# A change to a kernel

A Trainium2 kernel in Tile. Each change is traced through the code before it is run; then its result is given, and at the end why.

## The inputs

From the reference program:

~~~python
D_MODEL = 1024
BATCH = 1
SEQ = 2048
DEPTH = 1
N_Q_HEADS = 16
N_KV_HEADS = 2
HEAD_DIM = 64
Q_GROUP = N_Q_HEADS // N_KV_HEADS
ATTN_WIDTH = N_Q_HEADS * HEAD_DIM
KV_WIDTH = N_KV_HEADS * HEAD_DIM
WINDOW = 128
BLOCK = 128
NEG_INF = -1e30
NUM_BUCKETS = 32
MAX_DISTANCE = 128
POOL_WINDOWS = (2, 4, 8, 16)
N_POOL_GROUPS = 4
POOL_WIDTH = D_MODEL
POOL_GROUP_WIDTH = POOL_WIDTH // N_POOL_GROUPS
DEEPNORM_ALPHA = (2 * DEPTH) ** 0.25
DEEPNORM_BETA = (8 * DEPTH) ** -0.25
LN_EPS = 1e-5
SPLITS = (ATTN_WIDTH, KV_WIDTH, KV_WIDTH, ATTN_WIDTH, POOL_WIDTH, POOL_WIDTH, D_MODEL, D_MODEL)
IN_WIDTH = sum(SPLITS)
kernel_name = "hybrid_swa_sink_pool_deepnorm_adaln"
_drawn_inputs = setup_inputs
def setup_inputs(seed: int = 0) -> dict:
    key = jax.random.key(seed)
    ks = jax.random.split(key, 16)
    f32 = jnp.float32
    n = lambda k, shape: jax.random.normal(k, shape, f32)
    return {
        "x": n(ks[0], (BATCH, SEQ, D_MODEL)),
        "c": n(ks[1], (BATCH, D_MODEL)),
        "rel_bias": 0.5 * n(ks[2], (NUM_BUCKETS, N_Q_HEADS)),
        "w_ada": 0.1 * D_MODEL ** -0.5 * n(ks[3], (DEPTH, D_MODEL, 3 * D_MODEL)),
        "b_ada": 0.01 * n(ks[4], (DEPTH, 3 * D_MODEL)),
        "w_in": D_MODEL ** -0.5 * n(ks[5], (DEPTH, D_MODEL, IN_WIDTH)),
        "sinks": n(ks[6], (DEPTH, N_Q_HEADS)),
        "w_pool_mix": POOL_GROUP_WIDTH ** -0.5 * n(ks[7], (DEPTH, N_POOL_GROUPS, POOL_GROUP_WIDTH, POOL_GROUP_WIDTH)),
        "pool_scale": 1.0 + 0.1 * n(ks[8], (DEPTH, POOL_WIDTH)),
        "w_attn_proj": DEEPNORM_BETA * ATTN_WIDTH ** -0.5 * n(ks[9], (DEPTH, ATTN_WIDTH, D_MODEL)),
        "w_pool_proj": DEEPNORM_BETA * POOL_WIDTH ** -0.5 * n(ks[10], (DEPTH, POOL_WIDTH, D_MODEL)),
        "w_out": DEEPNORM_BETA * D_MODEL ** -0.5 * n(ks[11], (DEPTH, D_MODEL, D_MODEL)),
        "ln_gain": 1.0 + 0.02 * n(ks[12], (DEPTH, D_MODEL)),
        "ln_bias": 0.02 * n(ks[13], (DEPTH, D_MODEL)),
    }
def setup_inputs(seed=0):
    import zlib
    import numpy as np
    out = dict(_drawn_inputs(seed))
    spreads = {}
    factors = {'c': 4.439,
     'rel_bias': 8.0,
     'w_ada': 4.447,
     'b_ada': 8.0,
     'sinks': 8.0,
     'pool_scale': 7.063,
     'w_attn_proj': 3.191,
     'ln_gain': 2.89,
     'ln_bias': 2.747}
    for name, (base, spread) in spreads.items():
        noise = np.random.default_rng([zlib.crc32(name.encode()), seed]).standard_normal(out[name].shape)
        drawn = base * np.exp(spread * noise) if base else spread * noise
        out[name] = __import__('jax').numpy.asarray(drawn.astype(out[name].dtype))
    for name, factor in factors.items():
        out[name] = (out[name] * factor).astype(out[name].dtype)
    return out
~~~

## The kernel

This version passes the check below. Parts that the changes do not touch are left out, as marked.

~~~python
import math
from contextlib import ExitStack
import numpy as np
import concourse.bass as bass
import concourse.tile as tile
from concourse import mybir
from concourse.masks import make_identity
from concourse._compat import with_exitstack
F32 = mybir.dt.float32
F32R = mybir.dt.float32r
AF = mybir.ActivationFunctionType
ALU = mybir.AluOpType
PSUM = bass.MemoryType.PSUM
DRAM = bass.MemoryType.DRAM
P = 128
D = 1024
S = 2048
KT = D // P
CH = 512
NCH = S // CH
NB = CH // P
HEADS = 16
HD = 64
# ... lines 24 to 28 left out
EPS = 1e-5
POOL_W = (2, 4, 8, 16)
ET = 384
TQ, TK, TV, TAG, TPG, TMA, TMP = 0, 8, 9, 10, 18, 26, 34
# ... lines 33 to 40 left out
class Ordered:
    def __init__(self, tc, engine):
        self.tc, self.engine = tc, engine
    def __getattr__(self, name):
        op = getattr(self.engine, name)
        return lambda *args, **kw: self.tc.keep_in_program_order(op(*args, **kw))
@with_exitstack
def kernel_body(
    ctx: ExitStack,
    tc: tile.TileContext,
    xt: bass.AP,
# ... lines 52 to 58 left out
    win: bass.AP,
    wpt: bass.AP,
    sinks: bass.AP,
    mix: bass.AP,
    pscale: bass.AP,
    wap: bass.AP,
    wpp: bass.AP,
    wout: bass.AP,
    gain: bass.AP,
    lnb: bass.AP,
    out: bass.AP,
):
    nc = tc.nc
    pe, act, dve, pool, sp = (Ordered(tc, e) for e in (nc.tensor, nc.scalar, nc.vector, nc.gpsimd, nc.sync))
# ... lines 73 to 78 stand in the diff
    ident = cp.tile([P, P], F32, name="ident")
    mod = cp.tile([P, 24], F32, name="mod")
    nsink = cp.tile([P, HEADS], F32, name="nsink")
    psc = cp.tile([P, KT], F32, name="psc")
    carry = cp.tile([P, KT, 16], F32, name="carry")
# ... lines 84 to 90 stand in the diff
    e_rep = dp.tile([P, HEADS, ET], F32, name="e_rep")
    gate_d = dp.tile([KT, P], F32, name="gate_d")
    set_names = ("B11", "T1", "T2", "B21", "T3", "B22", "T4", "B12")
    def set_store(name):
        return {n: dp.tile([2, P, 2, CH], F32, name=f"{name}_{n}") for n in set_names}
    u_d = [set_store(f"u{s}") for s in range(2)]
# ... lines 97 to 99 left out
    gates_d = {n: dp.tile([2, KT, 2, P, CH], F32, name=f"{n}_d") for n in ("ag", "pg", "ma", "mp")}
    y_d = dp.tile([S // P, P, KT, P], F32, name="y_d")
    def as32(ap):
        return ap.bitcast(F32)
    def low(engine, dst, src, hi):
        engine.tensor_tensor(dst, src, as32(hi), ALU.subtract)
    def mm(*args, **kw):
        pe.matmul(*args, **kw)
    def mm3(acc, whi, wlo, uhi, ulo, start, stop, **kw):
        mm(acc, whi, uhi, start=start, stop=False, **kw)
        mm(acc, whi, ulo, start=False, stop=False, **kw)
        mm(acc, wlo, uhi, start=False, stop=stop, **kw)
    def bank(tag="mm"):
        return ps.tile([P, CH], F32, tag=tag, bufs={"mm": 4, "lg": 2, "pt": 1, "pv": 1}[tag], name=tag)
    class Pools:
        def __init__(self, name, **bufs):
# ... lines 116 to 131 stand in the diff
            return self.c(name, tag="p")
        def a(self, name):
            return self.c(name, tag="a")
    def split_set(name, i, src, n=1, eng=None):
        a, d = eng or (nc.scalar, nc.vector)
        t = sets[name]
        dst = t[:, i : i + n]
        hi, lo = dst[:, :, 0, :], dst[:, :, 1, :]
        if n == 1:
            hi, lo = t[:, i, 0, :], t[:, i, 1, :]
        a.copy(hi, src)
        low(d, lo, src, hi)
    def build(ph, name, half, store, source=None, eng=None):
        r = ph.raw()
# ... lines 146 to 152 stand in the diff
        put(store, "B12", i, b12)
        put(store, "B21", i, b21)
        put(store, "B22", i, b22)
        nc.gpsimd.tensor_tensor(b12, b12, b11, ALU.subtract)
        put(store, "T1", i, b12)
        nc.gpsimd.tensor_tensor(b22, b22, b12, ALU.subtract)
        put(store, "T2", i, b22)
        nc.gpsimd.tensor_tensor(b21, b21, b22, ALU.subtract)
        put(store, "T4", i, b21)
        nc.gpsimd.tensor_tensor(b11, b22, b11, ALU.subtract)
        put(store, "T3", i, b11)
    class Quad:
        def __init__(self, srcs, consume, number=None, made=False):
# ... lines 166 to 172 stand in the diff
            return r
        def first(self, ph):
            if self.made:
                return self.made_pair(ph, 0)
            r2, p = ph.raw(), ph.raw()
            nc.sync.dma_start(r2, self.srcs[1])
            nc.sync.dma_start(p[:, 0:CH], self.srcs[0][:, 0:CH])
            nc.gpsimd.tensor_tensor(p[:, CH:], r2[:, 0:CH], r2[:, CH:], ALU.add)
            self.keep(0, p)
            return p
        def second(self, ph):
            if self.made:
                return self.made_pair(ph, 1)
            r2, p, self.p3 = ph.raw(), ph.raw(), ph.raw()
            a11 = ph.a("a11")
            nc.sync.dma_start(a11, self.srcs[0][:, 0:CH])
            nc.sync.dma_start(r2, self.srcs[1])
            nc.sync.dma_start(p[:, CH:], self.srcs[0][:, CH:])
            nc.gpsimd.tensor_tensor(self.p3[:, 0:CH], a11, r2[:, 0:CH], ALU.subtract)
            nc.gpsimd.tensor_tensor(p[:, 0:CH], r2[:, CH:], self.p3[:, 0:CH], ALU.subtract)
            nc.gpsimd.tensor_tensor(self.p3[:, CH:], p[:, CH:], p[:, 0:CH], ALU.subtract)
            self.keep(1, p)
            self.keep(2, self.p3)
            return p
        def third(self, ph):
            return self.made_pair(ph, 2) if self.made else self.p3
        def fourth(self, ph):
            r = ph.a("a22")
            nc.sync.dma_start(r, self.srcs[1][:, CH:])
            return r
    def pair_split(ph, raw, tiles=None):
        hi, lo = tiles or (ph.split(), ph.split())
        nc.scalar.copy(hi, raw)
        low(nc.vector, lo, raw, hi)
        return [(hi[:, x * CH : (x + 1) * CH], lo[:, x * CH : (x + 1) * CH]) for x in range(2)]
# ... lines 208 to 213 left out
    def product(acc, w, name, first=False, i0=0, i1=4):
        t = sets[name]
        hi, lo = w
        for i in range(i0, i1):
            cols = slice(i * P, (i + 1) * P)
            mm3(
                acc,
                hi[:, cols],
                lo[:, cols],
                t[:, i, 0, :],
                t[:, i, 1, :],
                first and i == 0,
                i == 3,
                skip_group_check=True,
            )
    def front(ph, q, tick):
        w = pair_split(ph, q.first(ph))
        a, b = bank(), bank()
        product(a, w[0], "B11", True)
        tick()
        product(b, w[1], "T1", True)
        tick()
        return a, b
# ... lines 237 to 269 left out
    def ring(ph, groups, opened, hooks, after):
# ... lines 271 to 277 left out
        for gi, grp in enumerate(groups):
            pos[:] = [gi, 0]
            back(ph, grp, opened, tick)
            if gi + 1 < len(groups):
                opened = [front(ph, q, tick) for q in groups[gi + 1]]
        return after(tick) if after else None
    PLAN = (
        (0, "B11", 0), (1, "B11", 1), (2, "T1", 0), (4, "T1", 1), (5, "T2", 0), (6, "T2", 1), (8, "B21", 0),
        (9, "B21", 1), (11, "T3", 0), (12, "T3", 1), (14, "B22", 0), (15, "B22", 1), (17, "T4", 0), (18, "T4", 1),
    )
    def planned(hooks, ph, store, last, skip=()):
        for p, name, half in PLAN:
# ... lines 290 to 292 left out
            hooks.setdefault(key, []).append(lambda name=name, half=half: build(ph, name, half, store))
        return hooks
    def kv_quad(ph, s):
        vts = []
        def consume(ph, mi, t, src):
            if mi == 0:
                take_k(s, t, src)
            else:
                vt = ph.c("vt")
                nc.scalar.copy(vt, src)
                vts.append((t, vt))
        def turn():
            if s > 0:
# ... lines 306 to 313 stand in the diff
            if kind == "silu":
# ... lines 315 to 322 stand in the diff
        def consume(ph, mi, t, src):
            k = m + mi
            g = ph.c("ga")
            nc.sync.dma_start(g, gates_d["ma"][s, k, t])
# ... lines 327 to 333 stand in the diff
            nc.sync.dma_start(g, gates_d["mp"][s, m + mi, t])
            nc.vector.tensor_tensor(g, src, g, ALU.mult)
# ... lines 336 to 369 stand in the diff
        for b in range(NB):
            pe.transpose(vtp[:, b].rearrange("p a d -> p (a d)"), vt[:, b * P : (b + 1) * P], ident)
        dst = vv[:, 1 + NB * t : 1 + NB * (t + 1)]
        nc.scalar.copy(dst[:, :, :, 0:HD], vtp)
        for kv in range(2):
            low(nc.vector, dst[:, :, kv, HD:], vtp[:, :, kv, :], dst[:, :, kv, 0:HD])
    def take_k(s, t, kp):
        if s > 0 and t == 0:
            nc.vector.tensor_copy(kk[:, :, :, 0:P], kk[:, :, :, 2 * CH :])
        c0 = P + t * CH
        for kv in range(2):
            src = kp[kv * HD : kv * HD + HD, :]
            for half in (kv, 1 - kv):
                dst = kk[half * HD : half * HD + HD, kv, :, c0 : c0 + CH]
                nc.scalar.copy(dst[:, 0, :], src)
                low(nc.vector, dst[:, 1, :], src, kk[kv * HD : kv * HD + HD, kv, 0, c0 : c0 + CH])
    def bias_rows(ph):
        rel = ph.t.tile([HEADS, BUCKETS], F32, tag="c", bufs=ph.bufs["c"], name="rel")
        nc.scalar.dma_start(rel, relT)
        et = ph.t.tile([HEADS, ET], F32, tag="c", bufs=ph.bufs["c"], name="et")
        nc.gpsimd.memset(et, BIG)
        bk = buckets()
        for b in range(BUCKETS):
            ds = np.nonzero(bk == b)[0]
            if len(ds) == 0:
                continue
            lo_t, hi_t = 255 - int(ds[-1]), 255 - int(ds[0])
            n = hi_t - lo_t + 1
            assert n == len(ds)
            nc.gpsimd.tensor_scalar(
                et[:, lo_t : hi_t + 1], rel[:, b : b + 1].to_broadcast([HEADS, n]), -1.0, None, ALU.mult
            )
        nc.gpsimd.dma_start(e_d, et)
    def spread_bias(j):
        nc.scalar.dma_start(e_rep[:, 2 * j : 2 * j + 2, :], e_d[2 * j : 2 * j + 2, :].partition_broadcast(P))
    def projection(us):
        acc = bank()
        def part(w, k0, k1):
            hi, lo = w
            for k in range(k0, k1):
                u = us[k // 4][:, k % 4]
                cols = slice(k * P, (k + 1) * P)
                mm3(acc, hi[:, cols], lo[:, cols], u[:, 0, :], u[:, 1, :], k == 0, k == KT - 1)
        return acc, part
    def moving_u():
        return (sets["B11"], sets["B21"]), (sets["T2"], sets["B22"])
    def first_q(ph, tick):
        raw, hi, lo = ph.raw(), ph.split(), ph.split()
        nc.sync.dma_start(raw, win[TQ])
        nc.scalar.copy(hi, raw)
        low(nc.vector, lo, raw, hi)
        accs = []
        for us in moving_u():
            acc, part = projection(us)
            part((hi, lo), 0, KT)
            accs.append(acc)
        return accs
    def attention(ph, s, q0, nxt):
        tp = ph.t
# ... lines 429 to 435 stand in the diff
            hi, lo = ph.split(), ph.split()
            if kind == "mix":
                src = wmix_d[m].rearrange("p s k d -> p s (k d)")
                nc.sync.dma_start(as32(hi), src[:, 0])
                nc.sync.dma_start(as32(lo), src[:, 1])
                return None, hi, lo
            raw = ph.raw()
            nc.sync.dma_start(raw, win[TQ + m])
            return raw, hi, lo
        def take_q(acc):
            qs = tp.tile([P, 2, CH], F32R, tag="qs", bufs=3, name="qs")
            for h in range(2):
                a = h * HD
                act.activation(qs[a : a + HD, h, :], acc[a : a + HD, :], AF.Copy, scale=-0.125)
            for h in range(2):
                a, b = h * HD, (1 - h) * HD
                dve.scalar_tensor_tensor(
                    qs[b : b + HD, h, :], acc[a : a + HD, :], -0.125, as32(qs[a : a + HD, h, :]), ALU.mult, ALU.subtract
                )
            return qs
        def bias_tile(j):
            bt = tp.tile([P, 2, 2 * P], F32, tag="bt", bufs=2, name="bt")
# ... lines 458 to 460 left out
        def pool_sums(m, t, acc):
            g = m // 2
            w = POOL_W[g]
            vb = tp.tile([P, 16 + CH], F32, tag="vb", bufs=1, name="vb")
            act.copy(vb[:, 16:], acc)
            act.copy(vb[:, 0:16], carry[:, m, :])
            act.copy(carry[:, m, :], acc[:, CH - 16 :])
            cur, k = vb, 1
            while k < w:
                nx = tp.tile([P, 16 + CH], F32, tag="nxt", bufs=2, name="nxt")
                lo_t = 16 - (w - 2 * k)
                pool.tensor_tensor(nx[:, lo_t:], cur[:, lo_t:], cur[:, lo_t - k : 16 + CH - k], ALU.add)
                cur, k = nx, 2 * k
            if s == 0 and t == 0:
                pool.tensor_tensor(cur[:, 16:32], cur[:, 16:32], fix[:, g, :], ALU.mult)
            return cur
        def pool_diff(m, cur, acc):
            pl = tp.tile([P, CH], F32, tag="pl", bufs=1, name="pl")
            dve.scalar_tensor_tensor(pl, cur[:, 16:], 1.0 / POOL_W[m // 2], acc, ALU.mult, ALU.subtract)
            return pl
# ... lines 481 to 488 stand in the diff
                return
            if (half, t) == (0, 1):
                pool.tensor_tensor(x, x, kept[kind, 0, 0], ALU.subtract)
                put(store, "T1", i, x)
                return
            if (half, t) == (1, 0):
                put(store, "B21", i, x)
                return
            put(store, "B22", i, x)
            b11, t1, b21 = kept[kind, 0, 0], kept[kind, 0, 1], kept[kind, 1, 0]
            pool.tensor_tensor(t1, x, t1, ALU.subtract)
            put(store, "T2", i, t1)
            pool.tensor_tensor(b21, b21, t1, ALU.subtract)
            put(store, "T4", i, b21)
            pool.tensor_tensor(b11, t1, b11, ALU.subtract)
            put(store, "T3", i, b11)
        def score_mms(j, b, q, qs):
            k0 = P if s == 0 and b == 0 else 0
            lg = bank("lg").rearrange("p (h k) -> p h k", h=2)
            for h in range(2):
                for hl in range(2):
                    mm(
                        lg[:, h, k0:],
# ... lines 512 to 516 left out
            return lg, k0
        def turn_mms(L, k0):
            pt = ps.tile([P, 2, 2, P], F32, tag="pt", bufs=1, name="pt")
            for hf in range(k0 // P, 2):
                for h in range(2):
                    pe.transpose(pt[:, hf, h, :], L[:, h, hf * P : (hf + 1) * P], ident)
            return pt
        def value_mms(j, b, k0, pth, ptl):
            pv = bank("pv")[:, 0 : 2 * P].rearrange("p (h q) -> p h q", h=2)
            todo = [(hf, x) for hf in range(k0 // P, 2) for x in (pth, ptl)]
            for n, (hf, x) in enumerate(todo):
                mm(pv, vv[:, b + hf, j // 4, :], x[:, hf], start=n == 0, stop=n == len(todo) - 1)
            return pv
        slots = []
        for j in range(KT):
            slots += [("mix", j, 0), ("mix", j, 1)]
            if j + 1 < KT:
# ... lines 534 to 539 stand in the diff
        parts, accs, sums = {}, {}, {}
        lgs, Ls, pvs, outs, ags, pgs = {}, {}, {}, {}, {}, {}
        fill, opened = [], []
        act.activation(warm, mhalf, AF.Exp)
        def open_fronts():
            pairs = []
            for q in nxt_group:
                pairs.append((pair_split(ph, q.first(ph)), bank(), bank()))
                opened.append(pairs[-1][1:])
            for w, a, b in pairs:
                fill.extend([lambda w=w, b=b, i=i: product(b, w[1], "T1", True, i, i + 2) for i in (0, 2)])
            for w, a, b in pairs:
                fill.extend([lambda w=w, a=a, i=i: product(a, w[0], "B11", True, i, i + 2) for i in (0, 2)])
        for n in range(N + 4):
            j, t, b = n // U, n // NB % 2, n % NB
            if n < N:
                lgs[n] = score_mms(j, n % U, b, qs[j, t])
            pt = None
            if n - 1 in Ls:
                L, k0 = Ls.pop(n - 1)
                pt = turn_mms(L, k0)
            if n - 2 in pvs:
                pv = pvs.pop(n - 2)
                jj, tt, bb = (n - 2) // U, (n - 2) // NB % 2, (n - 2) % NB
                if bb == 0:
                    outs[jj, tt] = tp.tile([P, CH], F32, tag="o", bufs=2, name="o")
# ... lines 566 to 577 left out
            if n < N:
                lg, c0 = lgs.pop(n)
                L = tp.tile([P, 2, 260], F32, tag="L", bufs=3, name="L")
                nm = tp.tile([P, 2], F32, tag="nm", bufs=4, name="nm")
                sm = tp.tile([P, 2], F32, tag="sm", bufs=4, name="sm")
                act.copy(L[:, :, 256], nsink[:, 2 * j : 2 * j + 2])
                for h in range(2):
                    dve.tensor_tensor_reduce(
                        L[:, h, c0:256],
                        lg[:, h, c0:],
                        bts[j][:, h, c0:],
                        1.0,
                        nsink[:, 2 * j + h : 2 * j + h + 1],
                        ALU.add,
# ... lines 592 to 594 left out
                    act.activation(
                        L[:, h, c0:257],
                        L[:, h, c0:257],
                        AF.Exp,
                        bias=nm[:, h : h + 1],
                        scale=-1.0,
                        accum_out=sm[:, h : h + 1],
                    )
            if pt is not None:
# ... lines 604 to 611 stand in the diff
                kind, m, st = slots[i]
                if n % 2 == 0:
                    accs[kind, m, st], parts[i] = projection(us[st])
                parts[i](tiles[i // 2][1:], 4 * (n % 2), 4 * (n % 2) + 4)
            elif fill:
                fill.pop(0)()
            if pt is not None:
                pvs[n - 1] = value_mms((n - 1) // U, (n - 1) % U, k0, pth, ptl)
            w = n // 4 + 1
            if n % 4 == 0 and 2 * w < len(slots):
                tiles[w] = fetch(*slots[2 * w][:2])
            if w in tiles and tiles[w][0] is not None:
                raw, hi, lo = tiles[w]
                if n % 4 == 1:
# ... lines 626 to 632 stand in the diff
                    qs[m, st] = take_q(accs.pop(("q", m, st)))
            for st in range(2):
                if n % U == 2 + 2 * st and ("mix", j, st) in accs:
                    sums[j, st] = pool_sums(j, st, accs["mix", j, st])
                    pgs[j, st] = ld("pg", gates_d["pg"][s, j, st])
                if n % U == 4 + 2 * st and (j, st) in sums:
                    pl = pool_diff(j, sums.pop((j, st)), accs.pop(("mix", j, st)))
                    finish("p", pin_d[s], j, st, pl, pgs.pop((j, st)))
            for x in [x for x in outs if n == x[0] * U + x[1] * NB + NB + 1]:
                finish("a", ain_d[s], *x, outs.pop(x), ags.pop(x))
            if n in (26, 42):
                build(ph, "T1", n // 42, nxt_store, eng=(act, pool))
            if n == N - 6:
                open_fronts()
            if n in (N - 6, N - 5):
                build(ph, "B11", n - N + 6, nxt_store, eng=(act, dve))
            if n in (N - 4, N - 3):
                build(ph, "B21", n - N + 4, nxt_store, eng=(act, dve))
            if n in (N - 2, N - 1):
                build(ph, "T2", n - N + 2, nxt_store, eng=(act, dve))
# ... lines 653 to 656 left out
        return opened
    make_identity(nc, ident)
    nc.vector.memset(mhalf, -0.5)
    nc.vector.memset(carry, 0.0)
    for g, w in enumerate(POOL_W):
        nc.vector.memset(fix[:, g, :], 1.0)
        for i in range(w - 1):
            nc.vector.memset(fix[:, g, i : i + 1], w / (i + 1.0))
    nc.scalar.activation(warm, mhalf, AF.Sigmoid)
    def fold_parts(ph, g):
        mr = ph.c("mr")
        nc.sync.dma_start(mr, mix[g])
        ms = ph.split()
        mhi, mlo = ms[:, 0:CH], ms[:, CH:]
        nc.scalar.copy(mhi, mr)
        low(nc.vector, mlo, mr, mhi)
        for half in range(2):
            raw, hi, lo = ph.raw(), ph.split(), ph.split()
            nc.sync.dma_start(raw, wpt[g, half])
# ... lines 676 to 682 stand in the diff
                        cols = slice(ct * 256, (ct + 1) * 256)
                        mm3(acc[:, e], hi[:, a0 : a0 + P], lo[:, a0 : a0 + P], mhi[:, cols], mlo[:, cols], ct == 0, ct == 1)
                src = acc.rearrange("p e (m d) -> p e m d", m=2)
                st = [ph.c(n, F32R).rearrange("p (m e d) -> p m e d", m=2, e=2) for n in ("st_hi", "st_lo")]
                by = [x.rearrange("p m e d -> p e m d") for x in st]
                nc.scalar.copy(by[0], src)
                low(nc.vector, by[1], src, by[0])
                k = 4 * half + i
# ... lines 691 to 698 stand in the diff
        kv, turn = kv_quad(ph, s)
# ... lines 700 to 706 stand in the diff
        ct = ph.t.tile([P, KT], F32, tag="ct", bufs=1, name="ct")
        sg = ph.t.tile([P, KT], F32, tag="sg", bufs=1, name="sg")
        nc.sync.dma_start(ct, ccol)
        nc.scalar.dma_start(mod, bada)
        nc.scalar.activation(sg, ct, AF.Sigmoid)
        nc.vector.tensor_tensor(ct, ct, sg, ALU.mult)
        nc.vector.tensor_scalar(mod[:, KT:], mod[:, KT:], 1.0, None, ALU.add)
        def modulations(ms):
            acc = bank("pv")
            for n, m in enumerate(ms):
                wa = ph.raw()
# ... lines 718 to 762 stand in the diff
            )
# ... lines 764 to 797 stand in the diff
    def planned_b12(hooks, ph, s):
        for half in range(2):
            hooks.setdefault((-1, 3 + half), []).append(lambda half=half: build(ph, "T2", half, u_d[s], "B12"))
    def second_phase(ph, opened):
        groups, turn = gate_quads(ph, 1)
        hooks = {(1, 1): [turn]}
        for p, name, half in ((0, "T3", 0), (1, "T3", 1), (3, "T4", 0), (5, "T4", 1)):
            hooks.setdefault((0, p), []).append(lambda name=name, half=half: build(ph, name, half, u_d[1]))
# ... lines 806 to 812 stand in the diff
        return ring(ph, groups, opened, hooks, lambda tick: first_q(ph, tick))
    def pairs(make):
        return [[make(m), make(m + 2)] for m in (0, 4)]
    kv_stack = ExitStack()
    kvp = kv_stack.enter_context(tc.tile_pool(name="kvp", bufs=1))
# ... lines 818 to 837 stand in the diff
            phases.append((pairs(lambda m, s=s: attn_quad(s, m)), ain_d[s]))
            phases.append((pairs(lambda m, s=s: pool_quad(s, m)), pin_d[s]))
        outs = [out_quad(k) for k in range(0, S // P, 2)]
        phases.append(([outs[i : i + 2] for i in range(0, 8, 2)], wo_d))
        for i, (groups, store) in enumerate(phases):
            hooks = {}
            if i == 0:
                for p, name, half in ((0, "T3", 0), (1, "T3", 1), (3, "T4", 0), (5, "T4", 1)):
                    hooks.setdefault((0, p), []).append(lambda name=name, half=half: build(ph, name, half, ain_d[0]))
            else:
                planned(hooks, ph, store, False)
            after = None
            if i + 1 < len(phases):
                planned(hooks, ph, phases[i + 1][1], True)
                nxt = phases[i + 1][0][0]
                after = lambda tick, nxt=nxt: [front(ph, q, tick) for q in nxt]
            else:
                for name, src in (("gain", gain), ("lnb", lnb)):
                    vec[name] = wide(ph, len(vec))
                    nc.scalar.dma_start(vec[name], src.partition_broadcast(P))
            if i % 2 == 0:
                ta.clear()
            opened = ring(ph, groups, opened, hooks, after)
_INS = ['xt', 'xr', 'c', 'ccol', 'relT', 'wadat', 'wada', 'bada', 'win', 'wpt', 'sinks', 'mix', 'pscale', 'wap', 'wpp', 'wout', 'gain', 'lnb']
_OUT = (S, D)
def kernel(**inputs):
    import concourse.bacc as _bacc
    import concourse.tile as _tile
    from concourse.bass_utils import run_bass_kernel_spmd as _run
    a = {k: np.asarray(v) for k, v in inputs.items()}
    x = a["x"][0]
    wi = a["w_in"][0]
    def m_tiles(w, order=range(KT)):
        return w.reshape(KT, P, -1, P)[list(order)].transpose(2, 1, 0, 3).reshape(-1, P, D)
# ... lines 872 to 878 stand in the diff
        "relT": a["rel_bias"].T,
        "wadat": m_tiles(a["w_ada"][0][:, : 2 * D]),
        "wada": a["w_ada"][0][:, 2 * D :].T.reshape(KT, P, D),
        "bada": a["b_ada"][0].reshape(24, P).T,
        "win": np.concatenate([m_tiles(wi[:, :pin]), m_tiles(wi[:, pin + D :])]),
        "wpt": wi[:, pin : pin + D].T.reshape(4, 2, P, 2, CH).transpose(0, 3, 2, 1, 4).reshape(4, 2, P, D),
        "sinks": a["sinks"][0],
        "mix": a["w_pool_mix"][0].reshape(4, 2, P, 256).transpose(0, 2, 1, 3).reshape(4, P, 512),
        "pscale": a["pool_scale"][0].reshape(KT, P).T,
        "wap": m_tiles(a["w_attn_proj"][0], by_halves),
        "wpp": m_tiles(a["w_pool_proj"][0], by_halves),
        "wout": a["w_out"][0].reshape(KT, P, 2, CH).transpose(0, 2, 1, 3),
        "gain": a["ln_gain"][0],
        "lnb": a["ln_bias"][0],
# ... lines 893 to 895 left out
    for name in _INS:
        v = np.ascontiguousarray(laid[name])
        arrays[f"in_{name}_dram"] = v
        args.append(nc.dram_tensor(f"in_{name}_dram", v.shape, mybir.dt.from_np(v.dtype), kind="ExternalInput").ap())
    args.append(nc.dram_tensor("out_0_dram", _OUT, F32, kind="ExternalOutput").ap())
# ... lines 901 to 903 left out
    return r.results[0]["out_0_dram"].reshape(1, S, D)
~~~

## The check

Each version is built for the chip and then run in the instruction-level simulator with its race detector on. The run must end, and the outputs must be finite and agree with the reference within bounds. A version can fail by a data race, a semaphore race, a deadlock, NaN or inf, wrong values, a read of memory that it has not written, or a refusal by the build. The simulator fills memory that was never written with NaN and refuses most reads of bytes that still belong to an earlier tile. Tile gives a tile its slot at its first write; tiles of one tag take their slots in the order in which the code first writes them, while other ready work may be reordered; a deadlock over slots is found when the kernel is built.

## Change 1, to the kernel above

~~~diff
--- before.py
+++ after.py
@@ -73,6 +73,7 @@
     dp = ctx.enter_context(tc.tile_pool(name="dp", bufs=1, space=DRAM))
     cp = ctx.enter_context(tc.tile_pool(name="cp", bufs=1))
     ps = ctx.enter_context(tc.tile_pool(name="ps", bufs=1, space=PSUM))
+    wp = ctx.enter_context(tc.tile_pool(name="wp", bufs=1))
     def set_tile(pl, n):
         return pl.tile([P, 4, 2, CH], F32R, tag=f"set_{n}", name=f"set_{n}")
     sets = {n: set_tile(cp, n) for n in ("B11", "T1", "T2", "B21", "B22")}
@@ -84,7 +85,7 @@
     fix = cp.tile([P, 4, 16], F32, name="fix")
     mhalf = cp.tile([P, 1], F32, name="mhalf")
     warm = cp.tile([P, 1], F32, name="warm")
-    NQ = 1 + 2 * KT + 2 * 4
+    NQ = 8
     wmix_d = dp.tile([KT, P, 2, KT, P], F32, name="wmix_d")
     wq_d = dp.tile([NQ, 3, P, D], F32, name="wq_d")
     e_d = dp.tile([HEADS, ET], F32, name="e_d")
@@ -116,16 +117,16 @@
             self.name, self.bufs = name, bufs
         def __enter__(self):
             self.stack = ExitStack()
-            kw = dict(reuse_waits="tile")
-            self.w = self.stack.enter_context(tc.tile_pool(name=f"w_{self.name}", bufs=1, **kw))
-            self.t = self.stack.enter_context(tc.tile_pool(name=f"t_{self.name}", bufs=1, **kw))
+            self.t = self.stack.enter_context(tc.tile_pool(name=self.name, bufs=1, reuse_waits="tile"))
             return self
         def __exit__(self, *e):
             self.stack.close()
         def raw(self):
-            return self.w.tile([P, D], F32, tag="wr", bufs=self.bufs["wr"], name="w_raw")
+            return wp.tile([P, D], F32, tag="wr", bufs=4, name="w_raw")
         def split(self):
-            return self.w.tile([P, D], F32R, tag="wset", bufs=self.bufs["wset"], name="w_set")
+            return wp.tile([P, D], F32R, tag="wset", bufs=4, name="w_set")
+        def spare(self):
+            return self.t.tile([P, D], F32, tag="spare", bufs=self.bufs["spare"], name="spare")
         def c(self, name="c", dt=F32, tag="c"):
             return self.t.tile([P, CH], dt, tag=tag, bufs=self.bufs[tag], name=name)
         def p(self, name):
@@ -146,7 +147,7 @@
         nc.sync.dma_start(r, store[source or name][half].rearrange("p a b -> p (a b)"))
         split_set(name, 2 * half, r.rearrange("p (a b) -> p a b", a=2), 2, eng)
     def put(store, name, i, src):
-        nc.sync.dma_start(store[name][i // 2, :, i % 2, :], src)
+        nc.gpsimd.dma_start(store[name][i // 2, :, i % 2, :], src)
     def sums_to(store, i, b1, b2):
         b11, b12, b21, b22 = (x[:, n * CH : (n + 1) * CH] for x in (b1, b2) for n in range(2))
         put(store, "B11", i, b11)
@@ -166,7 +167,7 @@
             self.srcs, self.consume, self.number, self.made = srcs, consume, number, made
         def keep(self, i, src):
             if self.number is not None:
-                nc.sync.dma_start(wq_d[self.number, i], src)
+                nc.gpsimd.dma_start(wq_d[self.number, i], src)
         def made_pair(self, ph, i):
             r = ph.raw()
             nc.sync.dma_start(r, wq_d[self.number, i])
@@ -306,8 +307,8 @@
                 nc.vector.tensor_copy(vv[:, 0], vv[:, 2 * NB])
             for t, vt in vts:
                 turn_v(t, vt)
-        return Quad((win[TK], win[TV]), consume, 0, s > 0), turn
-    def gate_quad(s, name, base, m, kind, number):
+        return Quad((win[TK], win[TV]), consume), turn
+    def gate_quad(s, name, base, m, kind):
         def consume(ph, mi, t, src):
             g = ph.c("sig")
             nc.scalar.activation(g, src, AF.Sigmoid)
@@ -315,8 +316,8 @@
                 nc.vector.tensor_tensor(g, g, src, ALU.mult)
             elif kind == "scaled":
                 nc.vector.scalar_tensor_tensor(g, src, psc[:, m + mi : m + mi + 1], g, ALU.mult, ALU.mult)
-            nc.sync.dma_start(gates_d[name][s, m + mi, t], g)
-        return Quad((win[base + m], win[base + m + 1]), consume, number, s > 0)
+            nc.scalar.dma_start(gates_d[name][s, m + mi, t], g)
+        return Quad((win[base + m], win[base + m + 1]), consume)
     def wide(ph, i):
         return ph.t.tile([P, D], F32, tag=f"wide{i}", bufs=1, name=f"wide{i}")
     def attn_quad(s, m):
@@ -327,7 +328,7 @@
             if k not in ta:
                 ta[k] = wide(ph, k)
             nc.vector.tensor_tensor(ta[k][:, t * CH : (t + 1) * CH], src, g, ALU.mult)
-        return Quad((wap[m], wap[m + 1]), consume, 17 + m // 2, True)
+        return Quad((wap[m], wap[m + 1]), consume, m // 2, True)
     def pool_quad(s, m):
         def consume(ph, mi, t, src):
             g = ph.c("gp")
@@ -336,34 +337,37 @@
             dst = ta[m + mi][:, t * CH : (t + 1) * CH]
             nc.gpsimd.tensor_tensor(dst, g, dst, ALU.add)
             k = 8 * s + 4 * t
-            nc.sync.dma_start(
+            nc.gpsimd.dma_start(
                 y_d[k : k + 4, :, m + mi, :].rearrange("s p q -> p s q"), dst.rearrange("p (s q) -> p s q", s=4)
             )
-        return Quad((wpp[m], wpp[m + 1]), consume, 21 + m // 2, True)
+        return Quad((wpp[m], wpp[m + 1]), consume, 4 + m // 2, True)
     def out_quad(k):
         zs = {}
+        def small(ph, name):
+            return ph.t.tile([P, 1], F32, tag=name, bufs=4, name=name)
         def consume(ph, mi, n, src):
             r0 = (k + mi) * P
             if mi not in zs:
                 z = wide(ph, 2 + (k + mi) % 6)
                 nc.sync.dma_start(z, xr[r0 : r0 + P, :])
-                zs[mi] = [z, ph.t.tile([P, 2, 6], F32, tag="st6", bufs=4, name="st6"), 0]
-            z, st6, _ = zs[mi]
-            zs[mi][2] += 1
+                zs[mi] = [z, 0]
+            z = zs[mi][0]
+            zs[mi][1] += 1
             zn = z[:, n * CH : (n + 1) * CH]
             nc.vector.scalar_tensor_tensor(zn, zn, ALPHA, src, ALU.mult, ALU.add)
-            nc.vector.bn_stats(st6[:, n, :], zn)
-            if zs[mi][2] < 2:
+            if zs[mi][1] < 2:
                 return
-            mv = ph.t.tile([P, 2], F32, tag="mv", bufs=4, name="mv")
-            nc.vector.bn_aggr(mv, st6.rearrange("p a b -> p (a b)"))
-            rs = ph.t.tile([P, 1], F32, tag="rs", bufs=4, name="rs")
-            nc.vector.tensor_scalar(rs, mv[:, 1:2], EPS, None, ALU.add)
+            total, mean, down, rs = (small(ph, x) for x in ("total", "mean", "down", "rs"))
+            nc.scalar.activation(z, z, AF.Copy, accum_out=total)
+            nc.vector.tensor_scalar(mean, total, 1.0 / D, None, ALU.mult)
+            nc.vector.tensor_scalar(down, total, -1.0 / D, None, ALU.mult)
+            sq = ph.spare()
+            nc.scalar.activation(sq, z, AF.Square, bias=down, accum_out=rs)
+            nc.vector.tensor_scalar(rs, rs, 1.0 / D, EPS, ALU.mult, ALU.add)
             nc.gpsimd.tensor_tensor(rs, rs, mhalf, ALU.pow)
-            nc.vector.scalar_tensor_tensor(z, z, mv[:, 0:1], vec["gain"], ALU.subtract, ALU.mult)
-            nc.scalar.activation(z, z, AF.Copy, scale=rs)
-            nc.gpsimd.tensor_tensor(z, z, vec["lnb"], ALU.add)
-            nc.sync.dma_start(out[r0 : r0 + P, :], z)
+            nc.vector.scalar_tensor_tensor(z, z, mean, vec["gain"], ALU.subtract, ALU.mult)
+            nc.vector.scalar_tensor_tensor(z, z, rs, vec["lnb"], ALU.mult, ALU.add)
+            nc.scalar.dma_start(out[r0 : r0 + P, :], z)
         return Quad(tuple(y_d[k + i].rearrange("p k q -> p (k q)") for i in range(2)), consume)
     def turn_v(t, vt):
         vtp = ps.tile([P, NB, 2, HD], F32, tag="pt", bufs=1, name="vtp")
@@ -429,7 +433,7 @@
         us = moving_u()
         nxt_store, nxt_group = nxt
         def ld(name, src):
-            x = tp.tile([P, CH], F32, tag="ld", bufs=4, name=name)
+            x = tp.tile([P, CH], F32, tag="ld", bufs=3, name=name)
             nc.sync.dma_start(x, src)
             return x
         def fetch(kind, m):
@@ -481,8 +485,7 @@
         kept = {}
         def finish(kind, store, m, t, src, gate):
             i, half = m // 2, m % 2
-            x = tp.tile([P, CH], F32, tag=f"{kind}{half}{t}", bufs=1, name=f"{kind}{half}{t}")
-            kept[kind, half, t] = x
+            x = kept[kind, half, t] = fresh.pop((kind, half, t), None) or stage(kind, half, t)
             pool.tensor_tensor(x, src, gate, ALU.mult)
             if (half, t) == (0, 0):
                 put(store, "B11", i, x)
@@ -534,6 +537,9 @@
                 slots += [("q", j + 1, 0), ("q", j + 1, 1)]
         N = KT * 2 * NB
         U = 2 * NB
+        def stage(kind, half, t):
+            return tp.tile([P, CH], F32, tag=f"{kind}{half}{t}", bufs=1, name=f"{kind}{half}{t}")
+        fresh = {(kind, half, t): stage(kind, half, t) for kind in "ap" for half in range(2) for t in range(2)}
         qs = {(0, t): take_q(q0[t]) for t in range(2)}
         bts = {0: bias_tile(0)}
         tiles = {0: fetch(*slots[0][:2])}
@@ -604,8 +610,8 @@
                 low(dve, ptl[:, h0:], pt[:, h0:], pth[:, h0:])
             if n < N:
                 dve.reciprocal(sm, sm)
-                for h in range(2):
-                    dve.tensor_scalar(L[:, h, c0:256], L[:, h, c0:256], sm[:, h : h + 1], None, ALU.mult)
+                act.activation(L[:, 0, c0:256], L[:, 0, c0:256], AF.Copy, scale=sm[:, 0:1])
+                dve.tensor_scalar(L[:, 1, c0:256], L[:, 1, c0:256], sm[:, 1:2], None, ALU.mult)
                 Ls[n] = (L, c0)
             i = n // 2
             if i < len(slots):
@@ -626,7 +632,7 @@
                     act.copy(hi, raw)
                 if n % 4 == 2:
                     low(pool, lo, raw, hi)
-            if n % U == 7 and j + 1 < KT:
+            if n % U == 2 and j + 1 < KT:
                 bts[j + 1] = bias_tile(j + 1)
             for st in range(2):
                 if n % U == 6 + 2 * st - (U if st else 0) and (m := j + 1 - st) < KT and ("q", m, st) in accs:
@@ -676,7 +682,7 @@
             nc.scalar.copy(hi, raw)
             low(nc.gpsimd, lo, raw, hi)
             for i in range(0, 4, 2):
-                acc = bank("lg").rearrange("p (e c) -> p e c", e=2)
+                acc = bank("pt" if i else "pv").rearrange("p (e c) -> p e c", e=2)
                 for e in range(2):
                     for ct in range(2):
                         a0 = ct * CH + (i + e) * P
@@ -691,8 +697,8 @@
                 for hl in range(2):
                     dst = wmix_d[2 * g : 2 * g + 2, :, hl, k : k + 2, :].rearrange("m p k d -> p m k d")
                     nc.gpsimd.dma_start(dst, as32(st[hl]))
-    def get_u(u, s, k, t):
-        nc.sync.dma_start(u, xt[2 * s + t, :, k, :])
+    def get_u(u, s, k):
+        nc.sync.dma_start(u, xt[s, k])
         nc.vector.tensor_scalar(u, u, mod[:, 8 + k : 9 + k], mod[:, k : k + 1], ALU.mult, ALU.add)
         return u
     def gate_quads(ph, s):
@@ -700,7 +706,7 @@
         quads = [kv]
         for name, base, kind in (("ag", TAG, "silu"), ("pg", TPG, "scaled"), ("ma", TMA, ""), ("mp", TMP, "")):
             for m in range(0, KT, 2):
-                quads.append(gate_quad(s, name, base, m, kind, len(quads)))
+                quads.append(gate_quad(s, name, base, m, kind))
         groups = [quads[i : i + 2] for i in range(0, 14, 2)] + [quads[14:15], quads[15:17]]
         return groups, turn
     def first_phase(ph):
@@ -718,45 +724,54 @@
                 nc.sync.dma_start(wa, wadat[m])
                 for k in range(KT):
                     mm(acc[:, n : n + 1], wa[:, k * P : (k + 1) * P], ct[:, k : k + 1], start=k == 0, stop=k == KT - 1)
-            dst = mod[:, ms[0] : ms[-1] + 1 : 4]
+            dst = mod[:, ms[0] : ms[-1] + 1]
             nc.vector.tensor_tensor(dst, dst, acc[:, 0 : len(ms)], ALU.add)
+        def cols(t, n):
+            return t[:, n * CH : (n + 1) * CH]
         groups, turn = gate_quads(ph, 0)
-        def pre(dt):
-            return ph.t.tile([P, D], dt, tag="pre", bufs=2, name="pre")
+        for m in (0, 8, 4, 12):
+            modulations(range(m, m + 4))
+        starts = [pair_split(ph, q.first(ph)) for q in groups[0]]
+        xs = []
         for i in range(4):
-            modulations((i, 4 + i, 8 + i, 12 + i))
-            b11, b12, b21, b22 = (get_u(ph.p("u"), 0, k, t) for k in (i, 4 + i) for t in range(2))
-            put(u_d[0], "B12", i, b12)
-            split_set("B11", i, b11)
+            x = ph.raw()
+            xs.append(x)
+            get_u(x, 0, i)
+            put(u_d[0], "B12", i, cols(x, 1))
+            split_set("B11", i, cols(x, 0))
             t1 = ph.a("t1")
-            nc.gpsimd.tensor_tensor(t1, b12, b11, ALU.subtract)
+            nc.gpsimd.tensor_tensor(t1, cols(x, 1), cols(x, 0), ALU.subtract)
             split_set("T1", i, t1)
-            nc.gpsimd.tensor_tensor(t1, b22, t1, ALU.subtract)
-            split_set("T2", i, t1)
+        opened = []
+        for w in starts:
+            opened.append((bank(), bank()))
+            product(opened[-1][0], w[0], "B11", True)
+            product(opened[-1][1], w[1], "T1", True)
+        for i, x in enumerate(xs):
+            y = ph.spare()
+            get_u(y, 0, 4 + i)
+            b11, b12, b21, b22 = cols(x, 0), cols(x, 1), cols(y, 0), cols(y, 1)
+            nc.gpsimd.tensor_tensor(b12, b22, b12, ALU.subtract)
+            nc.gpsimd.tensor_tensor(b11, b12, b11, ALU.add)
+            split_set("T2", i, b11)
             split_set("B21", i, b21)
-            nc.gpsimd.tensor_tensor(b11, t1, b11, ALU.subtract)
-            split_set("T3", i, b11)
+            split_set("T3", i, b12)
             split_set("B22", i, b22)
-            nc.gpsimd.tensor_tensor(b21, b21, t1, ALU.subtract)
+            nc.gpsimd.tensor_tensor(b21, b21, b11, ALU.subtract)
             split_set("T4", i, b21)
-            fold_parts(ph, i)
-            if i == 0:
-                w = pair_split(ph, groups[0][0].first(ph), [pre(F32R), pre(F32R)])
-                a, b = bank(), bank()
-            product(a, w[0], "B11", True, i, i + 1)
-            product(b, w[1], "T1", True, i, i + 1)
-        opened = [(a, b), front(ph, groups[0][1], lambda: None)]
+        for g in range(2):
+            fold_parts(ph, g)
         nc.scalar.dma_start(psc, pscale)
         nc.scalar.dma_start(nsink, sinks.partition_broadcast(P))
         nc.vector.tensor_scalar(nsink, nsink, -1.0, None, ALU.mult)
-        cb = pre(F32)
+        cb = ph.t.tile([P, D], F32, tag="cb", bufs=1, name="cb")
         def gate_vector():
-            sg = ph.raw()
+            sg = ph.spare()
             nc.scalar.dma_start(cb, c.partition_broadcast(P))
             nc.scalar.activation(sg, cb, AF.Sigmoid)
             nc.vector.tensor_tensor(cb, cb, sg, ALU.mult)
         def modulation(m):
-            wa = ph.raw()
+            wa = ph.spare()
             nc.sync.dma_start(wa, wada[m])
             nc.vector.tensor_tensor_reduce(
                 wa, wa, cb, 1.0, mod[:, 16 + m : 17 + m], ALU.mult, ALU.add, mod[:, 16 + m : 17 + m]
@@ -764,34 +779,33 @@
         hooks = {}
         def at(group, pos, f):
             hooks.setdefault((group, pos), []).append(f)
-        def cols(t, n):
-            return t[:, n * CH : (n + 1) * CH]
         def u_next(i):
-            b = [ph.raw(), ph.raw()]
+            b = [ph.spare(), ph.spare()]
             for x, k in zip(b, (i, 4 + i)):
-                for t in range(2):
-                    get_u(cols(x, t), 1, k, t)
+                get_u(x, 1, k)
             sums_to(u_d[1], i, *b)
         def gate_rows():
             nc.scalar.dma_start(gate_d.rearrange("k p -> p k"), mod[:, 16:24], allow_slow_non_contiguous=True)
             nc.scalar.dma_start(cb, gate_d.rearrange("k p -> (k p)").partition_broadcast(P))
         def wo_part(i):
-            b = [ph.raw(), ph.raw()]
+            b = [ph.spare(), ph.spare()]
             for x, k in zip(b, (i, 4 + i)):
                 for n in range(2):
                     nc.sync.dma_start(cols(x, n), wout[k, n])
                 nc.vector.tensor_tensor(x, x, cb, ALU.mult)
             sums_to(wo_d, i, *b)
-        at(0, 5, gate_vector)
+        at(0, 1, gate_vector)
+        at(0, 12, lambda: fold_parts(ph, 2))
         at(1, 1, turn)
-        at(1, 5, lambda: bias_rows(ph))
+        at(1, 13, lambda: fold_parts(ph, 3))
+        at(2, 1, lambda: bias_rows(ph))
         for j in range(KT):
-            at(2 + j // 2, 3 + 5 * (j % 2), lambda j=j: spread_bias(j))
+            at(3 + j // 2, 3 + 5 * (j % 2), lambda j=j: spread_bias(j))
         for i in range(8):
-            at(1 + i // 3, (3, 7, 11)[i % 3], lambda i=i: modulation(i))
-        at(4, 1, gate_rows)
+            at(i // 4, (3, 5, 7, 9)[i % 4], lambda i=i: modulation(i))
+        at(2, 5, gate_rows)
         for i in range(4):
-            at(2 + i, 9, lambda i=i: u_next(i))
+            at(2 + i // 2, 9 + 3 * (i % 2), lambda i=i: u_next(i))
             at(5 + i, 4, lambda i=i: wo_part(i))
         planned_b12(hooks, ph, 0)
         return ring(ph, groups, opened, hooks, lambda tick: first_q(ph, tick))
@@ -806,7 +820,7 @@
         for i in range(8):
             src = (wap, wpp)[i // 4]
             m = 2 * (i % 4)
-            q = Quad((src[m], src[m + 1]), None, 17 + i)
+            q = Quad((src[m], src[m + 1]), None, i)
             for x, f in ((4, q.first), (8, q.second)):
                 hooks.setdefault((1 + i if i < 6 else 2 + i - 6, x + (i >= 6)), []).append(lambda f=f: f(ph))
         planned_b12(hooks, ph, 1)
@@ -818,20 +832,20 @@
     kk = kvp.tile([P, 2, 2, P + 2 * CH], F32R, name="kk")
     vv = kvp.tile([P, 2 * NB + 1, 2, P], F32R, name="vv")
     def late_sets(pl):
-        sets["T3"], sets["T4"] = set_tile(pl, "T3"), set_tile(pl, "T4")
-    with Pools("g0", wr=5, wset=4, p=4, c=5, a=2) as ph:
+        sets["T4"], sets["T3"] = set_tile(pl, "T4"), set_tile(pl, "T3")
+    with Pools("g0", spare=2, p=4, c=5, a=2) as ph:
         late_sets(ph.t)
         q0 = first_phase(ph)
-    with Pools("a0", wr=2, wset=4) as ph:
+    with Pools("a0") as ph:
         opened = attention(ph, 0, q0, (u_d[1], gate_quads(ph, 1)[0][0]))
-    with Pools("g1", wr=6, wset=5, p=4, c=5, a=2) as ph:
+    with Pools("g1", spare=2, p=4, c=5, a=2) as ph:
         late_sets(ph.t)
         q0 = second_phase(ph, opened)
-    with Pools("a1", wr=2, wset=4) as ph:
+    with Pools("a1") as ph:
         opened = attention(ph, 1, q0, (ain_d[0], pairs(lambda m: attn_quad(0, m))[0]))
     kv_stack.close()
     ta, vec = {}, {}
-    with Pools("mix", wr=5, wset=4, p=4, c=6, a=2) as ph:
+    with Pools("mix", spare=1, p=4, c=6, a=2) as ph:
         late_sets(ph.t)
         phases = []
         for s in range(2):
@@ -872,7 +886,7 @@
     by_halves = (0, 2, 4, 6, 1, 3, 5, 7)
     pin = 2 * D + 2 * P
     laid = {
-        "xt": x.reshape(NCH, CH, KT, P).transpose(0, 3, 2, 1),
+        "xt": x.reshape(2, 2, CH, KT, P).transpose(0, 3, 4, 1, 2),
         "xr": x,
         "c": a["c"][0],
         "ccol": a["c"][0].reshape(KT, P).T,
~~~

### Trace

1. The hunks in order.
 - New pool `wp`; `raw` moves to tag `wr`, 4 slots, and `split` to `wset`, 4 slots, shared by all phases. Before, `wr` had 5, 2, 6, 2, 5 and `wset` 4, 4, 5, 4, 4. New tag `spare`.
 - `NQ` is 8. kv and gate quads lose their numbers; the projections get 0..7.
 - `put`, `keep`, the gate stores, `y_d` and `out` change DMA queue.
 - `out_quad` replaces `bn_stats` by accumulated sums.
 - Attention: `ld` 3 slots, `fresh` stage tiles, one softmax scale on ScalarE, `bias_tile` at `n % U == 2`.
 - `fold_parts` takes banks `pv` and `pt`; two of its four calls become ring hooks.
 - `get_u` and `xt` are laid out anew; `first_phase` is reordered; hook positions move.

2. `wq_d` indices. `wap` quads read `m // 2`, 0..3, and `wpp` quads read `4 + m // 2`, 4..7. The producers use `i` in 0..7, with `src = (wap, wpp)[i // 4]` and `m = 2 * (i % 4)`. The numbers agree and fit 8 rows. The kv and gate quads have `number` None and `made` False, so `keep` writes nothing and `third` returns `self.p3`, which `second` sets. Closed.

3. `xt`. `x.reshape(2, 2, CH, KT, P).transpose(0, 3, 4, 1, 2)` gives [s, k, p, t, c]. `xt[s, k]` is [P, 2, CH] for a [P, 1024] destination: 1024 elements per partition in the same order t, c. The element counts match, and nothing printed flattens the source. Whether the DMA builder accepts differing ranks with equal counts is not shown; the source is contiguous per partition. Left as a small risk.

4. Combinations in `first_phase`. T1 = B12 - B11. New: `b12 = b22 - b12`, then `b11 = b12 + b11`, which is B22 - B12 + B11 = B22 - T1 = T2. T3 = T2 - B11 = B22 - B12, the new `b12`. T4 = B21 - T2. All equal the old values. The B12 store and the T1 readers precede the overwrites in code, so tracked dependencies hold them.

5. `modulations(range(m, m + 4))` writes `mod[:, m : m+4]` from four columns of `acc`. With m = 0, 8 run first, `get_u(x, 0, i)` for i = 0..3 reads shift 0..3 and scale 8..11, all ready. The second loop uses 4..7 and 12..15. Closed.

6. `wr` in `first_phase`. `first` uses two raws per quad, released after the split. Four `xs` raws then fill the tag until the second loop. In between no `raw()` is called, since `y` is `spare`. The `fold_parts` raws follow the last `xs` readers, none of which need a fold. No cycle.

7. `wset` at the same place. `starts` holds two pairs, four slots. The four products on them come before `fold_parts(ph, 0)` in code, and they need only B11 and T1, written by then. Inside a fold: `ms`, then `hi, lo` twice, five tiles on four slots. The second `lo` needs the first half's pair back, and those matmuls precede. Runs, given that all four slots are free when a fold begins.

8. Does that hold for the hooks `at(0, 12, lambda: fold_parts(ph, 2))` and `at(1, 13, lambda: fold_parts(ph, 3))`? `tick` and `back` are left out, so positions are rebuilt from the printed uses. A quad has seven products; `front` does B11 and T1 with a tick after each, and `back` does the other five. For a group of two: ten back products, then four front products of the next group, so fourteen ticks if `back` ticks once per product.

9. Where does counting start? `pos[:] = [gi, 0]` opens the group, and hooks exist at `(0, 0)`: `(0, "T3", 0)` in `second_phase`. Those must run, so the first tick sees 0. `PLAN` fits a period of fourteen: 17, 18 minus 14 is 3, 4, close to the explicit T4 positions 3 and 5. `planned_b12` rebuilds T2 at 3, after the fourth back product, which fits as well. Positions 0..9 are then back; 10 and 11 the first quad's front; 12 after the second quad's `product(a, w[0], "B11", True)`; 13 after its `product(b, w[1], "T1", True)`.

10. At 12 the second quad's `hi` and `lo` are still live: `w[1]` is columns CH..2CH of the same two tiles, read by the product after the tick. That leaves two `wset` slots. The fold takes `ms` (third) and `hi` (fourth); `lo` has none. Who could free one? `ms` and `hi` are freed by the fold's own `mm3`, whose third matmul reads `lo`. The pair is freed by `product(b, ...)`, issued later. Could TensorE run that earlier? `mm` is `pe.matmul`, and `pe` is `Ordered`, which passes each instruction to `keep_in_program_order`. So it cannot: `lo` waits for product b, product b waits behind the fold's matmuls, and those wait for `lo`. That is a cycle over slots.

11. Does it hinge on the count? Positions 12 and 13 are neighbours. If both lie in one front stretch, one falls between a quad's two products, where a pair is live, whichever base applies. An escape would need `back` to tick differently, which the unprinted lines decide. At a position with no live pair the fold fits as in step 7.

12. `wr` elsewhere. `second` needs three raws; with two `p3` of the current group held, a hooked `second` makes five. The held `p3` is read by `nc.scalar.copy`, not kept in order, and its `wset` slots come from products already queued. The hooked `second` has no TensorE work, so it waits and proceeds.

13. Attention. `fresh` tiles are named early but first written in `finish`, `pool.tensor_tensor(x, src, gate, ALU.mult)`, so no unwritten read. `bias_tile(j + 1)` at `n % U == 2` with 2 slots: block j - 1's last reader was at an earlier n. ScalarE scales head 0 and VectorE head 1 in disjoint columns of `L`. Closed.

14. `out_quad`. `total` sums z; `down` is minus the mean; Square with that bias sums the squared deviations; `rs` becomes (var + EPS)^-0.5. Last: (z - mean) * gain * rs + lnb, the same product regrouped. The Trainium skill allows per-partition bias and an accumulator output on ScalarE. Closed.

15. `fold_parts` in `pv` and `pt`: `turn` also uses `pt`, at (1, 1), and `modulations` uses `pv` before. Each group is evacuated by the copies into `st`, so the bank returns.

16. Weighing: numbers, layouts and indices close. The one chain that does not close is the hooked fold in the middle of a front with four shared `wset` slots, which the build should meet as a slot deadlock. The doubt left is the unprinted tick count in `back`. The forecast is a deadlock found at build; if the positions turn out clear, a pass is likelier than any other failure.

Verdict before the run: it deadlocks (chance of passing: 40 in 100).

### Result

The version deadlocked.

~~~text
DeadlockException: Deadlock detected!
Tile a22_1335 (needed by I-1336, InstDMACopy from kernel.py::202) is waiting for a slot of tag 'a' of pool 'g0' (bufs=2); all of that tag's slots are held by a11_1137, a11_1202.
Tile w_raw_1136 (needed by I-1141, InstTensorTensor from kernel.py::192) is waiting for a slot of tag 'wr' of pool 'wp' (bufs=4); all of that tag's slots are held by w_raw_1034, w_raw_1078, w_raw_1134, w_raw_1135.
Tile w_set_1036 (needed by I-1039, InstTensorTensor from kernel.py::106) is waiting for a slot of tag 'wset' of pool 'wp' (bufs=4); all of that tag's slots are held by w_set_1011, w_set_1012, w_set_1031, w_set_1035.
If the tiles on a line above must be live at the same time, raise bufs= for their tag or give some of them another tag.
  line 915, in kernel: with _tile.TileContext(nc) as tc:
~~~

## Trying a fix

Step 10 found this: `w_set_1011` and `w_set_1012` are the second quad's live pair, `w_set_1031` is `ms`, `w_set_1035` is `hi`, and `w_set_1036` is `lo`. The `wr` and `a` lines likely follow from it. Putting `ms` in `spare` frees the slot that `lo` needs.

~~~diff
--- before.py
+++ after.py
@@ -126,6 +126,6 @@
         def split(self):
             return wp.tile([P, D], F32R, tag="wset", bufs=4, name="w_set")
-        def spare(self):
-            return self.t.tile([P, D], F32, tag="spare", bufs=self.bufs["spare"], name="spare")
+        def spare(self, dt=F32):
+            return self.t.tile([P, D], dt, tag="spare", bufs=self.bufs["spare"], name="spare")
         def c(self, name="c", dt=F32, tag="c"):
             return self.t.tile([P, CH], dt, tag=tag, bufs=self.bufs[tag], name=name)
@@ -673,5 +673,5 @@
         mr = ph.c("mr")
         nc.sync.dma_start(mr, mix[g])
-        ms = ph.split()
+        ms = ph.spare(F32R)
         mhi, mlo = ms[:, 0:CH], ms[:, CH:]
         nc.scalar.copy(mhi, mr)
~~~

At position 12 the live pair and the fold's `hi` and `lo` fill the four `wset` slots exactly; the second half waits only for matmuls already queued. No memory is added. Hooks after a fold may wait for one of the two `spare` slots, which those same matmuls free. The remaining risk is another slot cycle in a later phase, where `wr` and `wset` shrank and left-out lines decide, or a fault that the build had hidden. A pass is somewhat likelier. Chance of passing: 68 in 100.

The patched version passed the check.

The run confirms that moving `ms` off `wset` cures the slot cycle for the check; the patched version was not run on a chip. It adds no slot: `ms` now shares the two `spare` slots with other hooks such as `modulation` and `u_next`. "the second quad's live pair" and "At position 12" rest on left-out tick lines, as do the tile roles in part. The edit in `fold_parts` covers all four folds.

## Why change 1 failed

What decides the case is a rule on slots: a tile takes its slot at its first write, and a slot comes back only after the last use of its tile, read or write. With matmuls kept in program order by the `Ordered` class, a product issued after a hook cannot free its pair for a tile that the hook's own matmuls wait for. That a tile takes its slot at its first write comes from the check's text, and the order of the matmuls from that class.

The starting kernel called `fold_parts` during setup, with the first quad's pair in tag `pre`, outside `wset`.

On a chip. The build stops while the instructions are being ordered, so no program exists and nothing reaches a chip.

The trace in hindsight. The forecast of a deadlock was right, and step 10 decided it. No second fault showed in the run of the patched version.

Steps 8, 9 and 11 rebuilt the tick count from left-out lines; the message and the passing run fit a pair that is live when a fold runs, without naming the hook. Step 12 also rested on left-out lines, and did not count the fold's own raws in `wr`. The passing run closes the rank doubt of step 3 for the build.

To carry over. When work that takes slots of a shared tag and feeds matmuls of its own is moved into a hook between two products of one operand pair, add the pair still live to the tiles the hook must hold at once. Compare the sum with `bufs`, given that a product kept in program order behind the hook's matmuls cannot free the pair before them.
